# A change to a kernel

A Trainium2 kernel in raw Bass. Each change is traced through the code before it is run; then its result is given, and at the end why.

## The inputs

From the reference program:

~~~python
D_MODEL = 1024
BATCH = 1
SEQ = 1024
DEPTH = 1
DEC_BATCH = 8
DEC_SEQ = 8
PAST_LEN = 4096
PAGE_SIZE = 128
POOL_WINDOWS = (2, 4, 8, 16)
POOL_GROUPS = len(POOL_WINDOWS)
POOL_GROUP_DIM = D_MODEL // 8
POOL_DIM = POOL_GROUPS * POOL_GROUP_DIM
POOL_STATE = max(POOL_WINDOWS) - 1
N_HEADS = 8
QK_NOPE = 64
QK_ROPE = 32
QK_HEAD = QK_NOPE + QK_ROPE
V_HEAD = 64
Q_LORA = 384
KV_LORA = 256
ATTN_DIM = N_HEADS * V_HEAD
ROPE_THETA = 10000.0
SCALE = QK_HEAD ** -0.5
Q_BLOCK = 128
NEG = -1e30
N_BRANCH = 2
OFF_KV = Q_LORA
OFF_KR = OFF_KV + KV_LORA
OFF_POOL = OFF_KR + QK_ROPE
OFF_GATE = OFF_POOL + POOL_DIM
IN_COLS = OFF_GATE + N_BRANCH * D_MODEL
PEER_HEADS = 8
PEER_NKEYS = 128
PEER_EXPERTS = PEER_NKEYS * PEER_NKEYS
PEER_QDIM = 256
PEER_HALF = PEER_QDIM // 2
PEER_TOPK = 16
PEER_BLOCK = 128
EPS = 1e-6
kernel_name = 'pool_mla_peer_hybrid_step'
~~~

The reference program's inputs, by name, type and shape:

~~~text
x_prompt: float32 [1, 1024, 1024]
x_sample: float32 [8, 8, 1024]
cache_ckv: float32 [1, 320, 128, 256]
cache_krope: float32 [1, 320, 128, 32]
state_pool: float32 [1, 8, 15, 512]
page_table: int32 [8, 32]
norm1_w: float32 [1, 1024]
w_in: float32 [1, 1024, 3232]
q_lat_norm_w: float32 [1, 384]
w_q_up: float32 [1, 384, 8, 96]
kv_lat_norm_w: float32 [1, 256]
w_uk: float32 [1, 256, 8, 64]
w_uv: float32 [1, 256, 8, 64]
q_norm_w: float32 [1, 96]
k_norm_w: float32 [1, 96]
w_attn_br: float32 [1, 512, 1024]
pool_lin_w: float32 [1, 4, 128, 128]
pool_scale: float32 [1, 512]
w_pool_br: float32 [1, 512, 1024]
w_out: float32 [1, 1024, 1024]
norm2_w: float32 [1, 1024]
peer_w_q: float32 [1, 1024, 2048]
peer_keys: float32 [1, 8, 2, 128, 128]
peer_u: float32 [1, 16384, 1024]
peer_v: float32 [1, 16384, 1024]
~~~

## The kernel

This version passes the check below. Parts that the changes do not touch are left out, as marked.

~~~python
from contextlib import ExitStack
import concourse.bass as bass
from concourse import mybir
F32 = mybir.dt.float32
U32 = mybir.dt.uint32
I32 = mybir.dt.int32
ALU = mybir.AluOpType
ACT = mybir.ActivationFunctionType
AX = mybir.AxisListType.X
ds = bass.ds
D, SEQ, DB, DQ = 1024, 1024, 8, 8
P = 128
KD = D // P
NS = DB * DQ
TOK = SEQ + NS
PT = SEQ // P
H, DN, DR, DH = 8, 64, 32, 96
QL, KL = 384, 256
G, STATE = 4, 15
PAD = 16
PAGE, NPAGES, NPHYS = 128, 32, 320
GP = 4
NK, TOPK = 128, 16
# ... lines 24 to 26 left out
ROUTES = PT * H + H // 2
# ... lines 28 to 49 left out
def need(eng, sem, value):
    if value > 0:
        eng.wait_ge(sem, value)
# ... lines 53 to 58 left out
N_IDS = ROUTES * TOPK
# ... lines 60 to 65 left out
def build(nc, I, O):
    with ExitStack() as ctx:
        ar = Arena(ctx.enter_context(nc.sbuf_tensor("arena", [P, TOP], F32)))
        const = ctx.enter_context(nc.sbuf_tensor("const", [P, CONST_COLS], F32))
        C, col = {}, 0
        for name, w in CONSTS:
# ... lines 72 to 78 stand in the diff
        sem = lambda n: ctx.enter_context(nc.semaphore(n))
        ps = ctx.enter_context(nc.psum_tensor("ps", [P, 8, 512], F32))
        rt = Route(env, sem)
        ex = Experts(env, sem, ps, rt)
        groups, tile, base = [], 0, None
        for i, tiles in enumerate(GROUPS_OF):
            groups.append(paced(i, tile, tiles, base))
            base, tile = groups[-1].done_at + (2 if i else 0), tile + tiles
        assert ex.end + GROUP_WORDS <= HALO, (ex.end, HALO)
        pr = Prompt(env, ex.end, ex.spare, sem, ps, rt, ex, groups)
        pg = Pages(env, ex.end, sem, ps, base + 8)
        sm = Sample(env, pg.end, ex.end, sem, ps, pg, pr)
        assert sm.end <= HALO, (sm.end, HALO)
        assert sm.last_store() <= route_slot(PT * H)
        block = ctx.enter_context(nc.Block())
        after = groups[1:] + [None]
# ... lines 95 to 177 left out
    def after(self, name, more=0):
# ... lines 179 to 183 left out
        self.i, self.tile0, self.tiles, self.base = i, tile0, tiles, base
        self.T, self.first, self.last = tiles * P, i == 0, tile0 + tiles == PT
# ... lines 186 to 229 left out
        self.at, self.after = p.at, p.after
# ... lines 231 to 234 left out
class Prompt:
    def __init__(self, env, r0, extra, sem, ps, rt, ex, groups):
        self.nc, self.I, self.O, self.C, self.env, self.ps, self.rt, self.ex, self.groups = (
            env["nc"], env["I"], env["O"], env["C"], env, ps, rt, ex, groups)
# ... lines 239 to 242 left out
        def take(*dims):
            nonlocal w
            n = 1
            for d in dims:
                n *= d
            w += n
            return self.ar.at(w - n, P, *dims)
        self.wukT, self.qlat0, self.qrope0 = take(H, KL), take(2, H * NS), take(H * NS)
        self.us, self.uspart = take(G, DB * (STATE + DQ)), [take(DB, STATE + DQ) for _ in range(2)]
        self.rows, self.zls = take(KL + DR), take(G, NS)
# ... lines 253 to 256 left out
        (self.sq_done, self.ss_done, self.std_done, self.xn_done, self.chunk_done, self.chunk_out, self.lat_done, self.kr_out) = (
            sem("a_" + n) for n in ("sq_done", "ss_done", "std_done", "xn_done", "chunk_done", "chunk_out", "lat_done", "kr_out"))
# ... lines 259 to 262 left out
        self.v_stored, self.k_stored, self.out_stored = [sem(f"b_v_stored{s}") for s in range(2)], sem("b_k_stored"), sem("b_out_stored")
        self.kT_in, self.vv_in = [sem(f"c_kT_in{s}") for s in range(2)], sem("c_vv_in")
        (self.s_done, self.max_done, self.exp_done, self.t_done, self.t_out, self.pv_done, self.o_out, self.at_done, self.at_out) = (
            sem("c_" + n) for n in ("s", "max", "exp", "t", "t_out", "pv", "o_out", "at", "at_out"))
        self.m_in = [sem(f"e_m_in{s}") for s in range(2)]
        self.gate_done, self.branch_done, self.sig_done, self.mix_done = (sem("e_" + n) for n in ("gate", "branch", "sig", "mix"))
        self.wout_in, self.res_in = [sem(f"f_wout_in{s}") for s in range(3)], sem("f_res_in")
        (self.h_done, self.h_out, self.root2_done, self.xn2_done, self.tp_done, self.tp_out, self.rows_stored) = (
            sem("f_" + n) for n in ("h", "h_out", "root2", "xn2", "tp", "tp_out", "rows"))
        self.p_in = [sem(f"g_p_in{s}") for s in range(3)]
        self.q_done, self.q_out, self.k_done, self.k_out = (sem("g_" + n) for n in ("q", "q_out", "k", "k_out"))
        self.stored = [sem(f"g_stored{b}") for b in range(2)]
# ... lines 275 to 280 left out
    def buf(self, word, *dims, parts=P):
        return self.ar.at(self.r0 + word, parts, *dims)
# ... lines 283 to 318 left out
    def pr(self, s):
# ... lines 320 to 324 left out
    def attn(self, g):
        return self.buf(16960, g.tiles, 512)
    def attnT(self, g):
        return self.buf(18496, 4, g.T)
    def m_ring(self, s):
        return self.buf((3072, 9216)[s], 24, P)
    def sig(self, g, s):
        return self.buf(16960 + 768 * s, 2, g.T)
    def prod(self, g):
        return self.buf(6144, 2, g.T)
    def mixed(self, g):
        return self.buf(12288, KD, g.T)
    def w_out(self, k):
        return self.buf((6912, 7936, 3072, 4096, 5120, 0, 1024, 2048)[k], D)
    def x_row(self, t):
# ... lines 340 to 347 stand in the diff
        return self.buf((12288, 13440, 18496)[s], 9, P)
    def qb(self, g, s):
        return self.buf(14592 + 384 * s, g.T)
    def score_rows(self, g, s):
        return self.buf(9216 + 768 * s, g.tiles, 2, NK)
    def cols(self, g):
        return slice(g.col0, g.col0 + g.T)
# ... lines 355 to 373 left out
    def begin(self, main, g):
        sp = main.to(0 if g.first else self.groups[g.i - 1].at("s1"))
        I, cols = self.I, self.cols(g)
        if g.first:
            sp.dma_start(self.xnT(g)[:, :, 0:g.T], I["xT"][:, :, cols]).then_inc(self.x_in, 16)
# ... lines 379 to 385 stand in the diff
            self.load_item(sp, g, j)
        for s, name in enumerate(("cos", "sin")):
            sp.dma_start(self.tab(g, s)[:, 0:g.T], I[name][:, cols]).then_inc(self.tabs_in, 16)
            if g.first:
                sp.dma_start(self.tab(g, s)[:, g.T:], I[name][:, SEQ:SEQ + NS]).then_inc(self.tabs_in, 16)
        if g.first:
            sp.dma_start(self.spread[0:H], I["spread"]).then_inc(self.units_in, 16)
# ... lines 393 to 398 stand in the diff
        width = 1024 if j < 13 else 768 if j < 17 else 512
        sp.dma_start(self.slot(j % 3)[:, 0:width], src).then_inc(self.w_in[j % 3], 16)
# ... lines 401 to 405 left out
        sp = main.to(g.after("k3"))
        sp.wait_ge(self.up_done, 10 * g.i + 4)
        self.load_item(sp, g, 14)
    def keep(self, main, g):
        O, T = self.O, g.T
        sp = main.to(g.after("k3"))
# ... lines 412 to 414 left out
        sp.dma_start(O["kropeT"][:, self.cols(g)], self.krT(g)[0:DR, 0:T]).then_inc(self.out_stored, 16)
        if g.first:
            sp.dma_start(O["ckvT"][:, :, SEQ:SEQ + NS], self.cT(g)[:, :, T:]).then_inc(self.out_stored, 16)
            sp.dma_start(O["kropeT"][:, SEQ:SEQ + NS], self.krT(g)[0:DR, T:]).then_inc(self.out_stored, 16)
# ... lines 419 to 423 left out
        sp = main.to(g.after(f"v{g.tiles - 1}"))
        sp.wait_ge(self.v_done, g.tile0 + g.tiles)
        self.load_item(sp, g, 15)
        for s in range(6):
            sp = main.to(g.after(f"sk{s}", 1))
            sp.wait_ge(self.head_out, 12 * g.i + 1 + s)
            dst = self.env["kn_dram"][s * P:(s + 1) * P, self.cols(g)] if s < 4 else self.env["kr_dram"][(s - 4) * P:(s - 3) * P, self.cols(g)]
            sp.dma_start(dst, self.k_out6(g)[:, s, 0:g.T]).then_inc(self.k_stored, 16)
# ... lines 432 to 436 left out
        if g.first:
            sp.wait_ge(self.sample_out, 2)
            sp.dma_start(self.env["new_rows"], self.rows[0:NS]).then_inc(self.out_stored, 16)
        sp = main.to(g.after("q5"))
# ... lines 441 to 446 left out
    def load_key(self, sp, g, h):
        n, kT = (g.tile0 + g.tiles) * P, self.kT(h % 2)
        sp.dma_start(kT[0:DN, 0:n], self.env["kn_dram"][h * DN:(h + 1) * DN, 0:n]).then_inc(self.kT_in[h % 2], 16)
        sp.dma_start(kT[64:96, 0:n], self.env["kr_dram"][h * DR:(h + 1) * DR, 0:n]).then_inc(self.kT_in[h % 2], 16)
    def load_keys(self, main, g):
        sp = main.to(g.after("lin3", 1))
        tiles = g.tile0 + g.tiles
        sp.wait_ge(self.k_stored, 96 * (g.i + 1))
        sp.wait_ge(self.out_stored, self.outs_need(g) - (48 if g.first else 0))
# ... lines 456 to 471 left out
    def load_merge(self, main, g):
        I, last = self.I, len(g.units) - 1
        sp = main.to(g.after(f"a{last - 2}"))
        sp.wait_ge(self.s_done, g.unit0 + last + 1)
        sp.dma_start(self.m_ring(0), I["w_merge"][0]).then_inc(self.m_in[0], 16)
        sp = main.to(g.after("a_end"))
# ... lines 478 to 485 left out
        sp = main.to(g.after("branch6"))
# ... lines 487 to 489 left out
        sp = main.to(g.after("gate7"))
        sp.wait_ge(self.gate_done, KD * g.i + 8)
        for k in range(5, KD):
            sp.dma_start(self.w_out(k), I["w_out"][:, k, :]).then_inc(self.wout_in[2], 16)
        sp = main.to(g.after("branch7"))
# ... lines 495 to 501 stand in the diff
            tile = g.tile0 + t
            dst = slice(tile * P, (tile + 1) * P)
# ... lines 504 to 522 stand in the diff
        by_unit = self.env["s_dram"][0:PT * 8].rearrange("(t u) p c -> t u p c", u=8)
        for h in range(H):
            for s in range(2):
# ... lines 526 to 530 left out
            if g.first and h >= 4:
# ... lines 532 to 535 left out
            for j in range(4):
                dst = by_unit[g.tile0:g.tile0 + g.tiles, 4 * m + j, 32 * i:32 * i + 32, :].rearrange("t p c -> p t c")
                sp.dma_start(dst, self.score_rows(g, h % 2)[32 * j:32 * j + 32].rearrange("p t s k -> p t (s k)")).then_inc(self.stored[h % 2], 16)
            if h == 3:
                sp = main.to(g.after("s8", 1))
                for b in range(2):
                    sp.wait_ge(self.stored[b], 256 * g.i + 128)
        sp = main.to(g.after("s_end", 1))
        for b in range(2):
            sp.wait_ge(self.stored[b], 256 * (g.i + 1))
# ... lines 546 to 557 left out
    def pe_project(self, main, g):
# ... lines 559 to 567 left out
        for j in range(11):
# ... lines 569 to 572 left out
            if j == 7:
                pe = main.to(g.at("sum_kv"))
                pe.wait_ge(self.sq_done, 4 * i + 4)
                pe.wait_ge(self.std_done, 3 * i + 1)
# ... lines 577 to 584 left out
            for k in range(KD):
                pe = main.to(g.at(f"chunk{j}", k / KD))
                if j == 0:
                    pe.wait_ge(self.xn_done, KD * i + k + 1)
                last = t.matmul(bank, w[:, k, :], xnT[:, k, :], start=k == 0, stop=k == KD - 1)
            last.then_inc(self.chunk_done, 1)
    def pe_pick(self, pe, g, u):
# ... lines 592 to 594 left out
        if u in (0, 5):
            pe.wait_ge(self.std_done, 3 * i + (2 if u == 0 else 3))
        if u < 4:
            pick, rows = self.C["pick_pair"][:, 6 - 2 * u:14 - 2 * u], P
        elif u == 4:
            pick, rows = self.C["ones"][0:DR, 0:H], DR
        elif u < 9:
            pick, rows = self.C["pick_pair"][:, 6 - 2 * (u - 5):14 - 2 * (u - 5)], P
        else:
            pick, rows = self.C["pick_quad"][:, 4 - 4 * (u - 9):12 - 4 * (u - 9)], P
# ... lines 605 to 889 left out
    def act_heads(self, main, g):
        s, ps, i, N, T = self.nc.scalar, self.ps, g.i, g.N, g.T
        sq, raw = self.sq(g), self.raw(g)
        def square(act, u, src, rows=P):
# ... lines 894 to 918 left out
        for u in range(4):
# ... lines 920 to 924 left out
            s.activation(raw[:, u, :], bank, ACT.Copy).then_inc(self.up_out, 1)
# ... lines 926 to 931 left out
        s.activation(self.rr(g, 0)[0:H], ps[0:H, 4, 0:N], ACT.Sqrt, bias=self.C["eps"][0:H], scale=1.0 / DH).then_inc(self.root_done, 1)
        for c in range(G):
# ... lines 934 to 937 left out
            s.activation(self.zl(g)[:, c, :], ps[:, 2 + c % 2, 0:N], ACT.Copy, scale=self.C["half_scale"][:, c:c + 1]).then_inc(self.zl_done, 1)
        if g.first:
            s.drain()
            s.activation(self.zls, self.zl(g)[:, :, T:], ACT.Copy).then_inc(self.sample_out, 1)
# ... lines 942 to 949 left out
    def act_attention(self, main, g):
        s, ps, i = self.nc.scalar, self.ps, g.i
        st, n = self.stats(), len(g.units)
        def exps(u):
# ... lines 954 to 959 left out
            s.activation(self.pr(u % 2)[:, 0:width], S[:, 0:width], ACT.Exp, bias=st[:, u % 2:u % 2 + 1],
                         accum_out=st[:, 4 + u % 4:5 + u % 4]).then_inc(self.exp_done, 1)
        def copied(u, part):
# ... lines 963 to 966 left out
            s.activation(self.prT()[:, lo:hi], ps[:, 6, 0:hi - lo], ACT.Copy).then_inc(self.t_out, 1)
# ... lines 968 to 979 left out
        for q in range(g.tiles):
            act = main.to(g.after(f"at{q}"))
            act.wait_ge(self.at_done, g.tile0 + q + 1)
            s.activation(self.attnT(g)[:, :, q * P:(q + 1) * P], ps[:, 2 + q % 2, :].rearrange("p (k t) -> p k t", k=4), ACT.Copy,
                         scale=0.5).then_inc(self.at_out, 1)
    def act_merge(self, main, g):
        s, ps, i, T = self.nc.scalar, self.ps, g.i, g.T
        for d in range(KD):
# ... lines 988 to 991 left out
            s.activation(self.sig(g, d % 2), ps[:, B:B + 2, 0:T], ACT.Tanh, scale=0.5).then_inc(self.sig_done, 1)
    def act_out(self, main, g):
        s, ps, st = self.nc.scalar, self.ps, self.stats()
        for q in range(g.tiles):
            act, tile = main.to(g.after("out7", q)), g.tile0 + q
# ... lines 997 to 1003 stand in the diff
            s.activation(self.xn2T(g)[:, :, q * P:(q + 1) * P], ps[:, 2 + 2 * q:4 + 2 * q, :].rearrange("p a (b c) -> p (a b) c", b=4),
                         ACT.Copy).then_inc(self.tp_out, 1)
    def act_scores(self, main, g):
        s, ps, i, T = self.nc.scalar, self.ps, g.i, g.T
        for j in range(2 * H):
            n = 16 * i + j
            if g.first and j >= 10 and j % 2 == 0:
# ... lines 1011 to 1015 left out
            s.activation(self.qb(g, j % 2), ps[:, 2 + j % 2, 0:T], ACT.Copy).then_inc(self.q_out, 1)
# ... lines 1017 to 1030 left out
    def dve_project(self, main, g):
# ... lines 1032 to 1040 left out
        dve.wait_ge(self.std_done, 3 * i + 1)
        v.reciprocal(self.rr(g, 0), self.rr(g, 0))
        v.drain()
        for k in range(KD):
            if k == 4:
                dve = main.to(g.after("sum_x", 2))
            v.scalar_tensor_tensor(out=xnT[:, k, :], in0=xnT[:, k, :], scalar=self.C["w1"][:, k:k + 1], in1=self.rr(g, 0), op0=mul,
                                   op1=mul).then_inc(self.xn_done, 1)
        dve = main.to(g.after("chunk5"))
        dve.wait_ge(self.std_done, 3 * i + 2)
# ... lines 1051 to 1056 left out
        dve.wait_ge(self.std_done, 3 * i + 3)
# ... lines 1058 to 1066 left out
    def dve_heads(self, main, g):
# ... lines 1068 to 1089 left out
        for s in range(6):
# ... lines 1091 to 1094 left out
            if s < 4:
                dve.wait_ge(self.up_out, 8 * i + 5 + s)
                for e in range(2):
                    rows = slice(64 * e, 64 * e + 64)
                    last = v.scalar_tensor_tensor(out=qT[0:DN, 2 * s + e, :], in0=raw[rows, s, :], scalar=wqk[rows, 0:1], in1=bank[rows], op0=mul, op1=mul)
            else:
                for e in range(4):
                    rows = slice(32 * e, 32 * e + 32)
# ... lines 1103 to 1105 left out
    def windows(self, main, g):
        v, i, T, uP, us4, C = self.nc.vector, g.i, g.T, self.uP(g), self.us4, self.C
        dve = main.to(g.at("q0"))
        dve.wait_ge(self.chunk_out, 9 * i + 9)
        dve.wait_ge(self.v_stored[1], self.v_need(1, g.tile0 + g.tiles))
# ... lines 1111 to 1119 left out
        for c in range(G):
            dve = main.to(g.at(f"q{c}"))
            src, ssrc = uP[:, c, 0:PAD + T], us4[c]
            for lv in range(c + 1):
                lo, sh = (2 << lv) - 1, 1 << lv
                dst, sdst = self.part(step % 2)[:, 0:PAD + T], self.uspart[step % 2]
# ... lines 1126 to 1142 left out
    def dve_attention(self, main, g):
        v, ps, st, n = self.nc.vector, self.ps, self.stats(), len(g.units)
        def maxima(u):
# ... lines 1146 to 1150 left out
            v.tensor_reduce(out=st[:, u % 2:u % 2 + 1], in_=S[:, 0:width], axis=AX, op=ALU.max, negate=True).then_inc(self.max_done, 1)
        def finished(u):
# ... lines 1153 to 1156 left out
            v.tensor_scalar(self.attn(g)[:, q, h * DN:(h + 1) * DN], ps[:, 7, 0:DN], st[:, 2 + u % 2:3 + u % 2], None, ALU.mult).then_inc(self.o_out, 1)
# ... lines 1158 to 1173 left out
    def dve_merge(self, main, g):
        v, ps, i, T = self.nc.vector, self.ps, g.i, g.T
        prod, mixed = self.prod(g), self.mixed(g)
        for d in range(KD):
# ... lines 1178 to 1180 left out
            v.scalar_tensor_tensor(out=prod, in0=self.sig(g, d % 2), scalar=1.0, in1=ps[:, 6:8, 0:T], op0=ALU.add, op1=ALU.mult)
            v.drain()
            v.tensor_tensor(mixed[:, d, :], prod[:, 0, :], prod[:, 1, :], ALU.add).then_inc(self.mix_done, 1)
    def dve_out(self, main, g):
        v, ps, st = self.nc.vector, self.ps, self.stats()
        for q in range(g.tiles):
# ... lines 1187 to 1202 stand in the diff
            n, h = 16 * i + j, j // 2
            if g.first and j >= 10 and j % 2 == 0:
                self.rt.find(main.to(0), h - 5)
# ... lines 1206 to 1212 stand in the diff
def by_batch(ap, h):
    return ap.rearrange("p (b h q) -> p h b q", b=DB, h=H)[:, h, :, :]
class Route:
    def __init__(self, env, sem):
        self.nc, self.C, self.ids, self.gates, ar = env["nc"], env["C"], env["ids"], env["gates"], env["ar"]
        w = ROUTE_AT
        def take(*dims):
            nonlocal w
            n = 1
            for d in dims:
                n *= d
            w += n
            return ar.at(w - n, P, *dims)
        self.s, self.s2 = take(2, NK), take(2, NK)
# ... lines 1227 to 1229 left out
        self.e2, self.ef, self.ex = take(2, TOPK), take(TOPK), take(TOPK)
# ... lines 1231 to 1233 left out
        self.s_in, self.s_used, self.b_done, self.e_done, self.done = (sem("h_" + n) for n in ("s_in", "s_used", "best", "exp", "done"))
# ... lines 1235 to 1237 left out
    def softmax(self, act, u):
        act.wait_ge(self.b_done, u + 1)
        need(act, self.done, u)
        self.nc.scalar.activation(self.ex, self.best, ACT.Exp, bias=self.negb, accum_out=self.sm).then_inc(self.e_done, 1)
# ... lines 1242 to 1281 left out
    def experts(self, dve, u):
# ... lines 1283 to 1302 left out
        v.tensor_scalar(self.gates[:, u * TOPK:(u + 1) * TOPK], self.ex, self.sm, None, ALU.mult)
        v.drain().then_inc(self.done, 1)
class Experts:
    XBUF = 5
    def __init__(self, env, sem, ps, rt):
        self.nc, self.I, self.O, self.C, self.env, self.rt, ar = env["nc"], env["I"], env["O"], env["C"], env, rt, env["ar"]
        self.ids, self.gates = env["ids"], env["gates"]
        w = XREP
        def take(*dims):
            nonlocal w
            n = 1
            for d in dims:
                n *= d
# ... lines 1316 to 1333 stand in the diff
        for q in range(NU):
            at[q % self.width(q)] += 1
            self.v_count.append(at[q % self.width(q)])
# ... lines 1337 to 1339 left out
    def width(k):
        return 4 if k < PT * 128 else 2
# ... lines 1342 to 1353 left out
    def pool(self, pool):
        for k in range(SLOTS):
            if k < NU:
# ... lines 1357 to 1359 left out
                need(pool, self.u_used, k - RING + 1)
# ... lines 1361 to 1368 left out
            yield
    def sync(self, sp):
        self.rt.load(sp, 4)
# ... lines 1372 to 1393 stand in the diff
            sp.dma_start(self.O["y_prompt"][t * P:t * P + P, :], self.h[t % 2]).then_inc(self.stored[t % 2], 16)
        else:
            sp.dma_start(self.O["y_sample"], self.h[t % 2][0:NS, :]).then_inc(self.stored[t % 2], 16)
    def tensor(self, pe):
        for k in range(SLOTS):
            q = k - LAG
            if q >= 0 and (q + 1) % self.width(q) == 0:
                t, r, w = q // 128, q % 128, self.width(q)
                q0 = q - w + 1
                last = r == (127 if t < PT else 63)
                pe.wait_ge(self.diag_done, q // 16 + 1)
                if r == w - 1:
                    need(pe, self.collected, t)
# ... lines 1407 to 1411 left out
                                                   self.v_ring[:, (q0 + j) % RING, n * 512:(n + 1) * 512], start=r == w - 1, stop=last)
                        if n:
                            mm.then_inc(self.v_used[j], 1)
# ... lines 1415 to 1426 stand in the diff
        for k in range(SLOTS):
            if k == 6:
                self.rt.softmax(act, 4)
            if k < NU:
                u, s = divmod(k, TOPK)
                if s == 15 and u + 5 < ROUTES:
                    self.rt.softmax(act, u + 5)
                if s == 15:
                    act.wait_ge(self.act_in, u + 1)
                    self.nc.scalar.activation(self.th, self.th, ACT.Tanh, scale=0.7978845608028654).then_inc(self.tanh_done, 1)
            t = (k + 24) // 128
            if 1 <= t <= PT:
                for j, ahead in enumerate((24, 12, 8, 4)):
# ... lines 1440 to 1445 stand in the diff
        if t and k % 128 < 16 and s == 0:
            dve.wait_ge(self.x_set, jg - 3)
        if k == 0:
            dve.wait_ge(self.x0_in, 256)
        dve.wait_ge(self.u_in[k % RING], 16 * (k // RING + 1))
        u = self.u_ring[:, k % RING, :]
        self.nc.vector.tensor_tensor_reduce(out=u, in0=u, in1=self.xrep[jg % self.XBUF], scale=1.0, scalar=0.0, op0=ALU.mult, op1=ALU.add,
                                            accum_out=self.a[:, k // 16 % 2, k % 16:k % 16 + 1]).then_inc(self.u_used, 1)
    def gelu_in(self, c):
# ... lines 1455 to 1458 left out
        v.tensor_tensor(self.a2, a, a, ALU.mult)
# ... lines 1460 to 1466 left out
    def diagonals(self, dve, c):
# ... lines 1468 to 1472 left out
        if c >= DIAGS:
            q = 16 * (c - DIAGS) + 16
            w0 = self.width(q - 16)
            for j in range(w0):
                dve.wait_ge(self.v_used[j], self.v_count[q - w0 + j])
        v.tensor_tensor(self.diag[:, c % DIAGS, :, :].rearrange("p (s j) e -> p s j e", j=w),
                        self.C["stack"].unsqueeze(1).unsqueeze(1).to_broadcast([P, 16 // w, w, 32]),
                        self.wt.rearrange("p (j s) -> p s j", j=w).unsqueeze(3).to_broadcast([P, 16 // w, w, 32]), ALU.mult).then_inc(self.diag_done, 1)
    def collect(self, dve, t):
        w, rows = (4, P) if t < PT else (2, NS)
        for j in range(w):
            dve.wait_ge(self.v_used[j], self.tile_counts[t][j])
        dve.wait_ge(self.h_in[t % 2], 16 * (t // 2 + 1))
        h = self.h[t % 2][0:rows, :]
        self.nc.vector.tensor_tensor(h, h, self.acc[0:rows].rearrange("p a b -> p (a b)"), ALU.add).then_inc(self.collected, 1)
    def vector(self, dve):
        rt = self.rt
        rt.find(dve, 3)
        for k in range(SLOTS):
# ... lines 1492 to 1500 left out
            if u + 5 < ROUTES:
# ... lines 1502 to 1507 left out
                if s == 15:
                    rt.experts(dve, u + 5)
# ... lines 1510 to 1515 stand in the diff
    PPB = NPAGES + 1
    def __init__(self, env, w, sem, ps, first):
        self.nc, self.I, self.C, self.env, self.first, ar = env["nc"], env["I"], env["C"], env, first, env["ar"]
        def take(parts, *dims):
            nonlocal w
            n = 1
            for d in dims:
                n *= d
            w += n
            return ar.at(w - n, parts, *dims)
        self.pages, self.new_page, self.wuk = [take(P, GP, PGW) for _ in range(3)], take(P, PGW), take(P, 2, 512)
        self.cTp, self.sqp = take(P, 2, KL + P), take(P, 2, 512)
        self.krsq, self.sskr, self.ssn, self.rk = take(P, GP + 1, DR), take(P, GP + 1), take(P, GP + 1, H), take(P, GP + 1, H)
        self.scs, self.pmax = [take(P, GP + 1, NS) for _ in range(2)], take(P, NS)
# ... lines 1530 to 1535 left out
        self.latT = take(P, 2, H * NS)
# ... lines 1537 to 1539 left out
        s0 = (GP + 1) * NS
        self.maxT, self.spread = [sp[0:NS, s0:s0 + P] for sp in self.small_ps], [sp[:, s0 + P:s0 + P + NS] for sp in self.small_ps]
        assert s0 + P + NS <= 512
        self.loaded, self.new_in, self.zeroed = sem("d_loaded"), sem("d_new_in"), sem("d_zeroed")
        self.page_in = [sem(f"d_page_in{par}") for par in range(3)]
        (self.t_done, self.t_out, self.key_done, self.s_done, self.ksq_done, self.ks_done, self.kr_sq, self.norm_in, self.norm_root,
         self.scaled, self.pm_done, self.pmT_done, self.m_done, self.corr_done, self.mb_done, self.shift_done, self.exp_done,
         self.pv_done, self.acc_out, self.lat_done, self.latT_done, self.latT_out) = (sem("d_" + n) for n in (
# ... lines 1548 to 1559 left out
    def load_rope(self, sp, b, done):
        for j in range(GP):
            sp.dma_start(self.qropes[b % 2][j * DR:(j + 1) * DR, j, :], self.env["qrs_dram"][:, b * NS:(b + 1) * NS]).then_inc(done, 16)
    def load_new(self, sp, b):
        need(sp, self.pv_done, b * GROUPS)
        rows = self.env["new_rows"]
        sp.dma_start(self.new_page[0:DQ, 1:PGW], rows[b * DQ:b * DQ + DQ, :]).then_inc(self.new_in, 16)
# ... lines 1567 to 1575 left out
        sp = main.to(self.first - 6)
# ... lines 1577 to 1587 left out
    def clear(self, main, prompt):
        g, pool = self.nc.gpsimd, main.to(self.first - 6)
        pool.wait_ge(prompt.k_out, 16 * len(GROUPS_OF))
        for b in range(2):
            pool.wait_ge(prompt.stored[b], 256 * len(GROUPS_OF))
# ... lines 1593 to 1657 left out
        last = DB * GROUPS
# ... lines 1659 to 1683 left out
        last = s.activation(self.cTp[:, j % 2, 0:wide], self.tp[:, 0:wide], ACT.Copy)
# ... lines 1685 to 1706 left out
        self.nc.scalar.activation(self.corr, self.m, ACT.Exp, bias=self.negm).then_inc(self.corr_done, 1)
# ... lines 1708 to 1711 left out
    def copy_result(self, act, b):
        act.wait_ge(self.latT_done, b + 1)
        for k in range(2):
            dst = self.latT[:, k, :].rearrange("p (h t) -> p h t", h=H)[:, :, b * DQ:b * DQ + DQ]
# ... lines 1716 to 1718 left out
        last = DB * GROUPS
# ... lines 1720 to 1755 left out
    def scale(self, dve, n, at, gi):
# ... lines 1757 to 1763 left out
        v.tensor_tensor(sc[:, 0:n, :].rearrange("p a (h q) -> p (a h) q", h=H),
                        self.small_ps[gi % 2][:, 0:n * NS].rearrange("p (a q) -> p a q", q=DQ), rkb, ALU.mult).then_inc(self.scaled, 1)
# ... lines 1766 to 1792 left out
    def divide(self, dve, b):
# ... lines 1794 to 1797 left out
        v.tensor_scalar(self.lat, self.acc[:, 1:KL + 1], self.rl, None, ALU.mult).then_inc(self.lat_done, 1)
# ... lines 1799 to 1804 left out
        last = DB * GROUPS
# ... lines 1806 to 1824 left out
class Sample:
    def __init__(self, env, w, over, sem, ps, pg, pr):
        self.nc, self.I, self.C, self.env, self.pg, ar = env["nc"], env["I"], env["C"], env, pg, env["ar"]
        def take(*dims):
            nonlocal w
            n = 1
            for d in dims:
                n *= d
            w += n
            return ar.at(w - n, P, *dims)
        self.wout = take(KD, D)
        first = w - KD * D
        self.ring = [ar.at(first + s * 24 * P, P, 24, P) for s in range(2)]
        self.xnT, self.zls = take(KD, NS), take(G, NS)
        self.mixed, self.sig, self.prod = take(KD, NS), take(2, 2 * NS), take(2, 2 * NS)
# ... lines 1840 to 1850 stand in the diff
        self.res_in, self.p_in = sem("s_res_in"), [sem(f"s_p_in{s}") for s in range(2)]
        (self.uv_done, self.at_out, self.h_done, self.h_out, self.std_done, self.xn_done, self.t_done, self.t_out) = (
             sem("s_" + n) for n in ("uv", "at_out", "h", "h_out", "std", "xn", "t", "t_out"))
        n = len(GROUPS_OF)
# ... lines 1855 to 1861 stand in the diff
        env = self.env
        sp = main.to(self.AT - 12)
        sp.dma_start(self.xnT, env["xns_dram"]).then_inc(self.x_in, 16)
        sp.dma_start(self.zls, env["zls_dram"]).then_inc(self.x_in, 16)
        for s in range(2):
            sp.dma_start(self.ring[s], self.I["w_merge"][s]).then_inc(self.w_in[s], 16)
        sp = main.to(self.AT)
# ... lines 1869 to 1875 stand in the diff
            sp = main.to(self.AT + 4 + 4 * (d - 1))
            sp.wait_ge(self.branch_done, self.m0 + d - 1)
            sp.dma_start(self.ring[d % 2], self.I["w_merge"][d]).then_inc(self.w_in[d % 2], 16)
        sp = main.to(self.AT + 6 + 4 * KD - 4)
        sp.wait_ge(self.branch_done, self.m0 + KD)
        sp.dma_start(self.wout, self.I["w_out"]).then_inc(self.wout_in, 16)
# ... lines 1882 to 1889 stand in the diff
                for s in range(2):
                    sp.wait_ge(self.k_done, self.s0 + 2 * h + s + 1)
                    sp.dma_start(self.pring[s], self.I["w_peer"][2 * h + 2 + s]).then_inc(self.p_in[s], 16)
            sp.wait_ge(self.k_out, self.s0 + h + 1)
# ... lines 1894 to 1900 stand in the diff
        t, ps = self.nc.tensor, self.ps
        pe = main.to(self.AT + 1)
        pe.wait_ge(self.uv_in, 16)
        pe.wait_ge(self.pg.latT_out, DB)
        for h in range(H):
            o = (h % 2) * DN
            for k in range(2):
                last = t.matmul(ps[o:o + DN, 6, h // 2 * NS:(h // 2 + 1) * NS], self.wuv[:, k, h * DN:(h + 1) * DN], self.latT[:, k, h * NS:(h + 1) * NS],
# ... lines 1909 to 1912 left out
        for d in range(KD):
            pe = main.to(self.AT + 4 + 4 * d)
            ring, bank, branch = self.ring[d % 2], ps[:, 6 + d % 2, :], ps[:, 2 + d % 2, :]
            pe.wait_ge(self.w_in[d % 2], self.w0 + 16 * (d // 2 + 1))
            if d >= 2:
                pe.wait_ge(self.mix_done, self.m0 + d - 1)
# ... lines 1919 to 1929 left out
        pe.wait_ge(self.mix_done, self.m0 + KD)
# ... lines 1931 to 1935 left out
        pe.wait_ge(self.xn_done, 1)
# ... lines 1937 to 1940 left out
        for h in range(H):
            for s in range(2):
                pe = main.to(self.AT + 24 + 4 * KD + 4 * h + 2 * s)
                pe.wait_ge(self.p_in[s], 16 * (h + 1))
                if h:
                    pe.wait_ge(self.q_out, self.s0 + 2 * h + s - 1)
# ... lines 1947 to 1950 left out
                pe.wait_ge(self.q_out, self.s0 + 2 * h + s + 1)
                if h >= 2:
                    pe.wait_ge(self.k_out, self.s0 + h - 1)
                t.matmul(ps[0:NS, 2 + h % 2, s * P:(s + 1) * P], self.qb[:, s, :], self.pring[s][:, 8, :], start=True, stop=True).then_inc(self.k_done, 1)
    def scalar(self, main):
# ... lines 1956 to 1958 left out
        s.activation(self.attnT, ps[:, 6, 0:4 * NS].rearrange("p (a b) -> p a b", a=4), ACT.Copy, scale=0.5).then_inc(self.at_out, 1)
        for d in range(KD):
            act = main.to(self.AT + 4 + 4 * d + 2)
            act.wait_ge(self.gate_done, self.m0 + d + 1)
            if d >= 2:
                act.wait_ge(self.mix_done, self.m0 + d - 1)
            s.activation(self.sig[:, d % 2, :], ps[:, 6 + d % 2, 0:2 * NS], ACT.Tanh, scale=0.5).then_inc(self.sig_done, 1)
        act = main.to(self.AT + 6 + 4 * KD + 8)
# ... lines 1967 to 1973 stand in the diff
        for h in range(H):
            for i in range(2):
                act = main.to(self.AT + 24 + 4 * KD + 4 * h + 2 * i + 1)
                act.wait_ge(self.q_done, self.s0 + 2 * h + i + 1)
                if h:
                    act.wait_ge(self.k_done, self.s0 + 2 * h + i - 1)
                s.activation(self.qb[:, i, :], ps[:, 6 + i, 0:NS], ACT.Copy).then_inc(self.q_out, 1)
    def vector(self, main):
        v, ps = self.nc.vector, self.ps
        for d in range(KD):
            dve = main.to(self.AT + 4 + 4 * d + 4)
            dve.wait_ge(self.sig_done, self.m0 + d + 1)
            dve.wait_ge(self.branch_done, self.m0 + d + 1)
            v.scalar_tensor_tensor(out=self.prod[:, d % 2, :], in0=self.sig[:, d % 2, :], scalar=1.0, in1=ps[:, 2 + d % 2, 0:2 * NS], op0=ALU.add, op1=ALU.mult)
            v.drain()
# ... lines 1989 to 2002 stand in the diff
            if h >= 2:
                dve.wait_ge(self.stored[h % 2], self.stored0 + 32 * (h // 2))
            v.tensor_copy(self.out[0:NS, h % 2, :], ps[0:NS, 2 + h % 2, 0:2 * P]).then_inc(self.k_out, 1)
_OUTS = {"y_prompt": (SEQ, D), "y_sample": (NS, D), "ckvT": (P, 2, TOK), "kropeT": (DR, TOK),
# ... lines 2007 to 2090 left out
~~~

## The check

Each version is built for the chip and then run in the instruction-level simulator with its race detector on. The run must end, and the outputs must be finite and agree with the reference within bounds. A version can fail by a data race, a semaphore race, a deadlock, NaN or inf, wrong values, a read of memory that it has not written, or a refusal by the build. The simulator fills memory that was never written with NaN and refuses most reads of bytes that still belong to an earlier tile.

## Change 1, to the kernel above

~~~diff
--- before.py
+++ after.py
@@ -72,7 +72,7 @@
             C[name] = const[:, col:col + w]
             col += w
         env = dict(nc=nc, I=I, O=O, ar=ar, C=C, const=const, ids=ar.at(LATE, P, N_IDS).bitcast(U32), gates=ar.at(LATE + N_IDS, P, N_IDS))
-        for name, shape in (("new_rows", [NS, KL + DR]), ("s_dram", [ROUTES, P, 2 * NK]), ("h_dram", [TOK, D]), ("xn2_dram", [TOK, D]),
+        for name, shape in (("new_rows", [NS, KL + DR]), ("s_dram", [ROUTES, P, 2 * NK]), ("h_dram", [TOK, D]),
                             ("xns_dram", [P, KD, NS]), ("zls_dram", [P, G, NS]), ("qls_dram", [P, 2, H * NS]), ("qrs_dram", [DR, H * NS]),
                             ("kn_dram", [H * DN, SEQ]), ("kr_dram", [H * DR, SEQ]), ("vv_dram", [SEQ, H * DN])):
             env[name] = nc.dram_tensor(name, shape, F32, kind="Internal").ap()
@@ -340,8 +340,6 @@
         return self.buf(9216 + D * t, D)
     def xn2(self, t):
         return self.buf(15424 + D * t, D)
-    def norm2(self):
-        return self.buf(18496, D)
     def xn2T(self, g):
         return self.buf(3072, KD, g.T)
     def p_ring(self, s):
@@ -379,7 +377,9 @@
             sp.dma_start(self.xnT(g)[:, :, g.T:], I["xT"][:, :, SEQ:SEQ + NS]).then_inc(self.x_in, 16)
             sp.dma_start(self.env["const"][:, 0:CONST_COLS], I["consts"]).then_inc(self.consts_in, 16)
         else:
-            sp.wait_ge(self.rows_stored, 32 * g.tile0)
+            sp.wait_ge(self.rows_stored, 16 * g.tile0)
+            if g.i == 1:
+                sp.wait_ge(self.ex.x0_in, 256)
             sp.wait_ge(self.tp_done, g.tile0)
             sp.dma_start(self.xnT(g), I["xT"][:, :, cols]).then_inc(self.x_in, 16)
         for j in range(3):
@@ -393,6 +393,7 @@
             for c in range(G):
                 sp.dma_start(self.us4[c][:, :, 0:STATE], I["stateT"][:, c, :, :]).then_inc(self.state_in, 16)
             sp.dma_start(self.wukT[0:DN], I["w_ukT"]).then_inc(self.ukT_in, 16)
+            sp.dma_start(self.ex.w2, I["norm2"]).then_inc(self.ex.w2_in, 16)
     def load_item(self, sp, g, j):
         I = self.I
         src = (I["w_front"][j] if j < 11 else I["w_uk"] if j == 11 else I["w_uv"] if j == 12 else I["w_qu"][j - 13] if j < 17 else I["pool_lin"])
@@ -495,7 +496,6 @@
         sp.wait_ge(self.branch_done, KD * g.i + 8)
         for t in range(g.tiles):
             sp.dma_start(self.x_row(t), I["x_tok"][(g.tile0 + t) * P:(g.tile0 + t + 1) * P, :]).then_inc(self.res_in, 16)
-        sp.dma_start(self.norm2(), I["norm2"]).then_inc(self.res_in, 16)
     def keep_rows(self, main, g):
         env = self.env
         for t in range(g.tiles):
@@ -504,19 +504,18 @@
             sp = main.to(g.at(f"tp{t}"))
             sp.wait_ge(self.h_out, tile + 1)
             sp.dma_start(env["h_dram"][dst, :], self.x_row(t)).then_inc(self.rows_stored, 16)
-            sp.wait_ge(self.xn2_done, tile + 1)
-            sp.dma_start(env["xn2_dram"][dst, :], self.xn2(t)).then_inc(self.rows_stored, 16)
             if t == 0:
                 sp.wait_ge(self.h_done, g.tile0 + g.tiles)
                 for j in range(2):
                     self.load_peer(sp, g, j)
         self.load_peer(sp, g, 2)
         sp = main.to(g.at("s0"))
-        sp.wait_ge(self.rows_stored, 32 * (g.tile0 + g.tiles))
+        sp.wait_ge(self.rows_stored, 16 * (g.tile0 + g.tiles))
         if g.first:
+            sp.wait_ge(self.xn2_done, 1)
             for j in range(4):
                 for i in range(4):
-                    sp.dma_start(self.ex.xrep[j][32 * i:32 * i + 32, :], env["xn2_dram"][32 * j:32 * j + 32, :]).then_inc(self.ex.x0_in, 16)
+                    sp.dma_start(self.ex.xrep[j][32 * i:32 * i + 32, :], self.xn2(0)[32 * j:32 * j + 32, :]).then_inc(self.ex.x0_in, 16)
     def load_peer(self, sp, g, j):
         sp.dma_start(self.p_ring(j % 3), self.I["w_peer"][j]).then_inc(self.p_in[j % 3], 16)
     def keep_scores(self, main, g):
@@ -997,7 +996,7 @@
             act.wait_ge(self.h_out, tile + 1)
             s.activation(self.xn2(q), self.x_row(q), ACT.Square, accum_out=st[:, 8 + q:9 + q])
             s.drain()
-            s.activation(st[:, 12 + q:13 + q], st[:, 8 + q:9 + q], ACT.Sqrt, bias=self.C["eps"], scale=1.0 / D).then_inc(self.root2_done, 1)
+            s.activation(self.ex.rinv[:, tile:tile + 1], st[:, 8 + q:9 + q], ACT.Sqrt, bias=self.C["eps"], scale=1.0 / D).then_inc(self.root2_done, 1)
         for q in range(g.tiles):
             act, tile = main.to(g.after(f"tp{q}")), g.tile0 + q
             act.wait_ge(self.tp_done, tile + 1)
@@ -1187,16 +1186,18 @@
             dve, tile = main.to(g.after("out7", q)), g.tile0 + q
             dve.wait_ge(self.h_done, tile + 1)
             if q == 0:
-                dve.wait_ge(self.res_in, 16 * (g.tile0 + g.tiles + g.i + 1))
+                dve.wait_ge(self.res_in, 16 * (g.tile0 + g.tiles))
+                if g.first:
+                    dve.wait_ge(self.ex.w2_in, 16)
             y = self.x_row(q)
             v.tensor_tensor(y, y, ps[:, 2 + 2 * q:4 + 2 * q, :].rearrange("p a b -> p (a b)"), ALU.add).then_inc(self.h_out, 1)
         for q in range(g.tiles):
             dve, tile = main.to(g.at(f"tp{q}")), g.tile0 + q
             dve.wait_ge(self.root2_done, tile + 1)
-            r = st[:, 12 + q:13 + q]
+            r = self.ex.rinv[:, tile:tile + 1]
             v.reciprocal(r, r)
             v.drain()
-            v.scalar_tensor_tensor(out=self.xn2(q), in0=self.x_row(q), scalar=r, in1=self.norm2(), op0=ALU.mult, op1=ALU.mult).then_inc(self.xn2_done, 1)
+            v.scalar_tensor_tensor(out=self.xn2(q), in0=self.x_row(q), scalar=r, in1=self.ex.w2, op0=ALU.mult, op1=ALU.mult).then_inc(self.xn2_done, 1)
     def dve_scores(self, main, g):
         v, ps, i = self.nc.vector, self.ps, g.i
         for j in range(2 * H):
@@ -1206,7 +1207,7 @@
             dve = main.to(g.after(f"s{j + 1}" if j + 1 < 2 * H else "s_end"))
             dve.wait_ge(self.k_done, n + 1)
             if j == 0:
-                dve.wait_ge(self.rows_stored, 32 * (g.tile0 + g.tiles))
+                dve.wait_ge(self.rows_stored, 16 * (g.tile0 + g.tiles))
             if j % 2 == 0 and (g.i or h >= 2):
                 dve.wait_ge(self.stored[h % 2], 256 * g.i + 64 * (h // 2))
             v.tensor_copy(self.score_rows(g, h % 2)[:, :, j % 2, :], ps[:, 4 + j % 2, 0:g.T].rearrange("p (t k) -> p t k", t=g.tiles)).then_inc(self.k_out, 1)
@@ -1316,18 +1317,18 @@
             w += n
             return ar.at(w - n, P, *dims)
         self.xrep = [take(D) for _ in range(self.XBUF)]
-        self.xt = take(D)
+        self.w2 = take(D)
         self.u_ring = take(RING, D)
         self.spare = w
         self.v_ring = take(RING, D)
         self.diag = take(DIAGS, 16, 32)
         self.h = [take(D) for _ in range(2)]
-        self.a, self.a2, self.th, self.wt = take(2, 16), take(16), take(16), take(16)
+        self.a, self.a2, self.th, self.wt, self.rinv = take(2, 16), take(16), take(16), take(16), take(PT + 1)
         self.end = w
         self.acc = ps[:, 0:2, :]
         self.u_in, self.v_in = [sem(f"i_u_in{j}") for j in range(RING)], [sem(f"i_v_in{j}") for j in range(RING)]
         self.u_used, self.v_used = sem("i_u_used"), [sem(f"i_v_used{j}") for j in range(4)]
-        self.x0_in, self.xt_in, self.x_set, self.h_in = sem("i_x0_in"), sem("i_xt_in"), sem("i_x_set"), [sem(f"i_h_in{b}") for b in range(2)]
+        self.x0_in, self.w2_in, self.x_one, self.x_set, self.h_in = sem("i_x0_in"), sem("i_w2_in"), sem("i_x_one"), sem("i_x_set"), [sem(f"i_h_in{b}") for b in range(2)]
         self.act_in, self.tanh_done, self.diag_done, self.collected = (sem("i_" + n) for n in ("act_in", "tanh", "diag", "collected"))
         self.stored = [sem(f"i_stored{b}") for b in range(2)]
         self.v_count, at, self.tile_counts = [], [0] * 4, []
@@ -1372,22 +1373,22 @@
         for k in range(SLOTS):
             if k < NU and k % TOPK == 4 and 5 <= k // TOPK + 5 < ROUTES:
                 self.rt.load(sp, k // TOPK + 5)
+            if k == 0:
+                self.load_rows(sp, 0)
             t, r = divmod(k, 128)
             if r == 80 and t < PT:
-                rows = P if t + 1 < PT else NS
-                need(sp, self.x_set, 4 * t)
-                sp.dma_start(self.xt[0:rows], self.env["xn2_dram"][(t + 1) * P:(t + 1) * P + rows, :]).then_inc(self.xt_in, 16)
+                self.load_rows(sp, t + 1)
             t, r = divmod(k - LAG, 128)
-            if 0 <= t <= PT and r == 40:
-                rows = P if t < PT else NS
-                need(sp, self.stored[t % 2], 16 * (t // 2))
-                sp.dma_start(self.h[t % 2][0:rows, :], self.env["h_dram"][t * P:t * P + rows, :]).then_inc(self.h_in[t % 2], 16)
             if 1 <= t <= PT and r == 10:
                 self.store(sp, t - 1)
             yield
         self.store(sp, PT)
         for b in range(2):
             sp.wait_ge(self.stored[b], 16 * ((PT + 2 - b) // 2))
+    def load_rows(self, sp, t):
+        rows = P if t < PT else NS
+        need(sp, self.stored[t % 2], 16 * (t // 2))
+        sp.dma_start(self.h[t % 2][0:rows, :], self.env["h_dram"][t * P:t * P + rows, :]).then_inc(self.h_in[t % 2], 16)
     def store(self, sp, t):
         sp.wait_ge(self.collected, t + 1)
         if t < PT:
@@ -1415,12 +1416,10 @@
             yield
     def replicate(self, act, jg):
         t, j = divmod(jg, 4)
-        act.wait_ge(self.xt_in, 16 * t)
-        if jg >= self.XBUF:
-            t0, j0 = divmod(jg - self.XBUF, 4)
-            act.wait_ge(self.u_used, 128 * t0 + 112 + 4 * j0 + 4)
-        for i in range(4):
-            last = self.nc.scalar.activation(self.xrep[jg % self.XBUF][32 * i:32 * i + 32, :], self.xt[32 * j:32 * j + 32, :], ACT.Copy)
+        act.wait_ge(self.x_one, jg - 3)
+        x = self.xrep[jg % self.XBUF]
+        for i in range(1, 4):
+            last = self.nc.scalar.activation(x[32 * i:32 * i + 32, :], x[0:32, :], ACT.Copy)
         last.then_inc(self.x_set, 1)
     def scalar(self, act):
         self.rt.softmax(act, 3)
@@ -1440,6 +1439,13 @@
                     if k == 128 * t - ahead and j < (4 if t < PT else 2):
                         self.replicate(act, 4 * t + j)
             yield
+    def normalise(self, dve, jg):
+        t, j = divmod(jg, 4)
+        dve.wait_ge(self.h_in[t % 2], 16 * (t // 2 + 1))
+        rows = slice(32 * j, 32 * j + 32)
+        self.nc.vector.drain()
+        self.nc.vector.scalar_tensor_tensor(out=self.xrep[jg % self.XBUF][0:32, :], in0=self.h[t % 2][rows, :], scalar=self.rinv[rows, t:t + 1],
+                                            in1=self.w2[rows, :], op0=ALU.mult, op1=ALU.mult).then_inc(self.x_one, 1)
     def dot(self, dve, k):
         t, m, j, s = self.place(k)
         jg = 4 * t + j
@@ -1510,6 +1516,11 @@
             t, r = divmod(k - LAG, 128)
             if 1 <= t <= PT and r == 2:
                 self.collect(dve, t - 1)
+            t = (k + 24) // 128
+            if 1 <= t <= PT:
+                for j, ahead in enumerate((24, 12, 8, 4)):
+                    if k == 128 * t - ahead and j < (4 if t < PT else 2):
+                        self.normalise(dve, 4 * t + j)
             yield
         self.collect(dve, PT)
 class Pages:
@@ -1840,11 +1851,11 @@
         self.attnT, self.st = take(4, NS), take(2)
         self.end = w
         w = over
-        self.wuv, self.x, self.w2, self.xn = take(2, 512), take(D), take(D), take(D)
+        self.wuv, self.x, self.xn = take(2, 512), take(D), take(D)
         self.pring = [take(9, P) for _ in range(2)]
         self.xn2T, self.qb, self.out = take(KD, NS), take(2, NS), take(2, 2 * NK)
         assert w <= pg.over, (w, pg.over)
-        self.latT = pg.latT
+        self.latT, self.w2, self.r = pg.latT, pr.ex.w2, pr.ex.rinv[0:NS, PT:PT + 1]
         self.AT = pg.group(DB * GROUPS + 1)[5] + 6
         self.ps = ps
         self.uv_in, self.x_in, self.wout_in = sem("s_uv_in"), sem("s_x_in"), sem("s_wout_in")
@@ -1855,7 +1866,7 @@
         self.gate_done, self.branch_done, self.sig_done, self.mix_done, self.w_in = pr.gate_done, pr.branch_done, pr.sig_done, pr.mix_done, pr.m_in
         self.q_done, self.q_out, self.k_done, self.k_out = pr.q_done, pr.q_out, pr.k_done, pr.k_out
         self.stored, self.rows_stored = pr.stored, pr.rows_stored
-        self.m0, self.w0, self.s0, self.stored0, self.rows0 = KD * n, 64 * n, 16 * n, 256 * n, 32 * PT
+        self.m0, self.w0, self.s0, self.stored0, self.rows0 = KD * n, 64 * n, 16 * n, 256 * n, 16 * PT
     def last_store(self):
         return self.AT + 24 + 4 * KD + 4 * H + 1
     def sync(self, main):
@@ -1869,7 +1880,6 @@
         sp.wait_ge(self.pg.latT_out, DB)
         sp.dma_start(self.wuv, self.I["w_uv"]).then_inc(self.uv_in, 16)
         sp.dma_start(self.x[0:NS], self.I["x_tok"][SEQ:SEQ + NS, :]).then_inc(self.res_in, 16)
-        sp.dma_start(self.w2, self.I["norm2"]).then_inc(self.res_in, 16)
         for s in range(2):
             sp.dma_start(self.pring[s], self.I["w_peer"][s]).then_inc(self.p_in[s], 16)
         for d in range(2, KD):
@@ -1882,8 +1892,6 @@
         sp = main.to(self.AT + 6 + 4 * KD + 12)
         sp.wait_ge(self.h_out, 1)
         sp.dma_start(env["h_dram"][SEQ:SEQ + NS, :], self.x[0:NS]).then_inc(self.rows_stored, 16)
-        sp.wait_ge(self.xn_done, 1)
-        sp.dma_start(env["xn2_dram"][SEQ:SEQ + NS, :], self.xn[0:NS]).then_inc(self.rows_stored, 16)
         for h in range(H):
             sp = main.to(self.AT + 24 + 4 * KD + 4 * h + 4)
             if h + 1 < H:
@@ -1894,7 +1902,7 @@
             i, m = h % 4, h // 4
             for j in range(2):
                 sp.dma_start(env["s_dram"][PT * 8 + 2 * m + j, 32 * i:32 * i + 32, :], self.out[32 * j:32 * j + 32, h % 2, :]).then_inc(self.stored[h % 2], 16)
-        sp.wait_ge(self.rows_stored, self.rows0 + 32)
+        sp.wait_ge(self.rows_stored, self.rows0 + 16)
         for b in range(2):
             sp.wait_ge(self.stored[b], self.stored0 + H // 2 * 32)
     def tensor(self, main):
@@ -1967,7 +1975,7 @@
         act.wait_ge(self.h_out, 1)
         s.activation(self.xn[0:NS], self.x[0:NS], ACT.Square, accum_out=self.st[0:NS, 0:1])
         s.drain()
-        s.activation(self.st[0:NS, 1:2], self.st[0:NS, 0:1], ACT.Sqrt, bias=self.C["eps"][0:NS], scale=1.0 / D).then_inc(self.std_done, 1)
+        s.activation(self.r, self.st[0:NS, 0:1], ACT.Sqrt, bias=self.C["eps"][0:NS], scale=1.0 / D).then_inc(self.std_done, 1)
         act = main.to(self.AT + 6 + 4 * KD + 15)
         act.wait_ge(self.t_done, 1)
         s.activation(self.xn2T.rearrange("p a b -> p (a b)"), ps[:, 4, :], ACT.Copy).then_inc(self.t_out, 1)
@@ -1989,14 +1997,14 @@
             v.tensor_tensor(self.mixed[:, d, :], self.prod[:, d % 2, 0:NS], self.prod[:, d % 2, NS:2 * NS], ALU.add).then_inc(self.mix_done, 1)
         dve = main.to(self.AT + 6 + 4 * KD + 7)
         dve.wait_ge(self.h_done, 1)
-        dve.wait_ge(self.res_in, 32)
+        dve.wait_ge(self.res_in, 16)
         x = self.x[0:NS]
         v.tensor_tensor(x, x, ps[0:NS, 2:4, :].rearrange("p a b -> p (a b)"), ALU.add).then_inc(self.h_out, 1)
         dve = main.to(self.AT + 6 + 4 * KD + 10)
         dve.wait_ge(self.std_done, 1)
-        v.reciprocal(self.st[0:NS, 1:2], self.st[0:NS, 1:2])
-        v.drain()
-        v.scalar_tensor_tensor(out=self.xn[0:NS], in0=x, scalar=self.st[0:NS, 1:2], in1=self.w2[0:NS], op0=ALU.mult, op1=ALU.mult).then_inc(self.xn_done, 1)
+        v.reciprocal(self.r, self.r)
+        v.drain()
+        v.scalar_tensor_tensor(out=self.xn[0:NS], in0=x, scalar=self.r, in1=self.w2[0:NS], op0=ALU.mult, op1=ALU.mult).then_inc(self.xn_done, 1)
         for h in range(H):
             dve = main.to(self.AT + 24 + 4 * KD + 4 * h + 4)
             dve.wait_ge(self.k_done, self.s0 + 2 * h + 2)
~~~

### Trace

**Step 1, hunks in order.**
1. `xn2_dram` is dropped from `env`.
2. `Prompt.norm2` (word 18496) is dropped.
3. `begin`: `rows_stored` need becomes 16 per tile; group 1 also waits `x0_in` 256.
4. First group loads `norm2` into `ex.w2`, semaphore `w2_in`.
5. The `norm2` load on `res_in` is dropped.
6. `keep_rows`: the xn2 store and its `xn2_done` wait go; `xrep[0..3]` now come from SBUF `xn2(0)`.
7. `act_out`: the root goes to `ex.rinv[:, tile]`.
8. `dve_out`: `res_in`, `w2_in`, `rinv` and `w2` replace the old names.
9. `dve_scores`: count 16.
10. `Experts`: `xt` becomes `w2`; `rinv` of 9 words; `x_one` and `w2_in` replace `xt_in`.
11. `sync`: `load_rows` at k = 0 and at r = 80.
12. `replicate`: waits `x_one`, copies partitions 0–31 to the other three blocks.
13. `normalise`, called from `vector`.
14. `Sample`: `w2` and `r` borrowed from Experts, counts halved, xn2 store gone.

**Step 2, stale names.** Do any printed readers of `xn2_dram`, `norm2()`, `xt` or `xt_in` remain? `keep_rows`, `sync`, `replicate` and Sample are all rewritten. `pr.ex` exists because `Prompt.__init__` stores `self.ex`, and Sample receives `pr`. `self.w2` is set in Sample's constructor before its use in `vector`.

**Step 3, row counts.** `rows_stored` gets one 16 per prompt tile, so after PT = 8 tiles it holds 128. `rows0 = 16 * PT` = 128, and the Sample adds one store for 144, matching `rows0 + 16`. `begin` with `16 * g.tile0` asks for every earlier row. `res_in` gets one DMA per tile, so `16 * (tile0 + tiles)` is exact. In Sample only `x` still uses its `res_in`, and 16 is full.

**Step 4, `w2`.** Its bytes are the old `xt`, before `self.spare`, so Prompt's spare takes do not touch them. The first DVE reader waits `w2_in` 16 in `dve_out` of group 0. Later DVE readers, Sample included, follow that wait on the same queue. No printed line writes it again.

**Step 5, the removed `xn2_done` wait.** It used to precede `load_peer(.., 2)` into words 18496–19648. What could still be read there? `norm2` is gone. `attnT` begins at 18496 and feeds the merge; the loop waits `h_done` for all tiles, and those matmuls follow the merge. Rings 0 and 1 lie at 12288–14592 over `mixed`, whose readers are the output matmuls, again behind `h_done`. Closed for the printed buffers.

**Step 6, `xrep` from `xn2(0)`.** The source is words 15424–16448. SP waits `xn2_done` 1, which fires when tile 0 has been written. Sixteen DMAs post 256, and `dot` waits `x0_in` 256 at k = 0. Does anything overwrite the source first? With three tiles at most (the 768-word strides), `qb` spans 14592–15360, `score_rows` 9216–10752, and peer rings end at 14592 or start at 18496. Group 1's loads are behind `if g.i == 1: sp.wait_ge(self.ex.x0_in, 256)`. Its compute starts from `x_in` data; the first waits of that compute are left out. The DMAs move 32 partitions per copy with leading-dim slices, which is legal.

**Step 7, `rinv`.** ACT writes column `tile` and posts `root2_done`; DVE waits, inverts in place, drains, uses it. Columns differ per tile; Sample uses column 8 on 64 partitions. The Trainium skill warns that a `[P,1]` scalar read just after its write on the same engine can be stale; `v.drain()` stands between, and `normalise` drains as well.

**Step 8, `load_rows` source.** Tile 0 at k = 0: group 0's rows are waited on by SP at `s0`, before slot 0 in program order. Tile 1 at k = 80, tile 4 at 464, tile 8 at 976. These are the slots where xn2 rows were formerly fetched. For tile 8 the Sample's last store must be at or before `route_slot(64)`; route 64 loads at k = 16·59 + 4 = 948, below 976, and SP waits `rows_stored` 144 at that last store.

**Step 9, `h` slots and the wait on `stored`.** Load of tile 2 needs `stored[0]` 16, from `store(0)` at k = LAG + 138, while the load is at k = 208. Tile 8: store(6) at LAG + 906, load at 976. Could SP wait on its own later store? Only if LAG ≥ 70. LAG's value is left out. Tile 1 needs 0. This is the main open number.

**Step 10, `h_in`.** Tile t waits `16 * (t // 2 + 1)`: tile 0 gives 16 on slot 0, tile 2 gives 32, tile 8 gives 80, which is five loads (0, 2, 4, 6, 8). Each reload waits for the store after `collect`, so two loads of one slot never fly together. `collect(t)` adds into `h` only long after `normalise(t)` has read it, with many instructions, drains among them, between on the same queue. The data is still the plain residual row at normalisation.

**Step 11, `xrep` reuse.** Buffer jg % 5. jg = 4 at k = 104 writes buffer 4, fresh. jg = 5 at k = 116 writes buffer 0, whose last dot by the old formula is k = 115. jg = 6 at 120 against last dot 119; jg = 7 at 124 against 123. Middle: jg = 16 at k = 488 takes buffer 1, held by jg = 11, ended at 383. Last: jg = 33 at 1012 takes buffer 3, held by jg = 28, ended at 1011. The dot's exact place in `vector` is left out, but `normalise` stands at the iteration's end. The drain puts those dots complete before the write, and before `x_one`, so removing ACT's `u_used` wait leaves its writes ordered too.

**Step 12, counts and circles.** After jg the value of `x_one` is jg − 3: 1 for jg = 4, 30 for jg = 33. ACT waits exactly that, and `x_set` keeps the same count for `dot`. Can ACT and DVE block each other? The calls sit at k % 16 = 8, 4, 8, 12, and ACT's printed softmax and tanh work is at s = 15, issued in earlier iterations. DVE's `normalise` needs the SP load 24 slots earlier. No circle appears.

**Step 13, legality.** In `normalise` both SBUF inputs and the scalar start on partition 32j, so no mismatched input quadrants; only the output starts at 0, which the lanes' start partitions permit as the former copies did across quadrants. ACT copies from partition 0 to 32, 64, 96 do not overlap their source. All is F32, so 9 extra words need only 4-byte alignment.

**Step 14, space.** `ex.end` grows by 9 words, 36 bytes. The total cannot be formed because RING, DIAGS and HALO are left out. Sample gives back 1024 words. Semaphores rise by one; the full count cannot be formed either. `h[0]` filled at k = 0 lies beyond `v_ring` and `diag`; Prompt's spare takes sum to 5232 words in the printed lines and serve group 0, issued before slot 0.

**Step 15, weighing.** No certain fault was found. Residual risks are LAG against 70 (a hang), then the 36-byte growth against the asserts. The riskiest new access is `normalise` overwriting `xrep[..][0:32]` one slot after its last dot, closed by `self.nc.vector.drain()` and the `x_one` wait. The forecast is that the version should pass.

Verdict before the run: it passes the check (chance of passing: 84 in 100).

### Result

The version passed the check. It also gave the right result on a Trainium2 chip.

## Why change 1 passed

A near version failed with a data race:

~~~text
RaceCondition: Single-core race (core 0)
WRITE(arena) without proper synchronization with prior op READ(arena) which is DVE instruction #989, but this WRITE is only synchronized with DVE instructions through #987.
Prior Instruction I-29954 : DVE TENSOR_TENSOR_REDUCE wait:S[i_u_in3]>=240 out=[dt.float32@arena_set+9216:[[52400, 128], [1, 1024]], dt.float32@arena_set+26131:[[52400, 128], [1, 1]]] in=[dt.float32@arena_set+9216:[[52400, 128], [1, 1024]], dt.float32@arena_set:[[52400, 128], [1, 1024]], 0, 1] isa_opcode=174 verify=True op_name=TENSOR_TENSOR_REDUCE rd1_en=True subdim=0 shape=CustomDveShape.TTSS imm2=0.0 row=1 perf_max=0 stateful=False 
[cut]
~~~

From that version to this one:

~~~diff
--- before.py
+++ after.py
@@ -1444,4 +1444,5 @@
         dve.wait_ge(self.h_in[t % 2], 16 * (t // 2 + 1))
         rows = slice(32 * j, 32 * j + 32)
+        self.nc.vector.drain()
         self.nc.vector.scalar_tensor_tensor(out=self.xrep[jg % self.XBUF][0:32, :], in0=self.h[t % 2][rows, :], scalar=self.rinv[rows, t:t + 1],
                                             in1=self.w2[rows, :], op0=ALU.mult, op1=ALU.mult).then_inc(self.x_one, 1)
~~~

The risk is in `normalise`. It overwrites partitions 0–31 of `self.xrep[jg % self.XBUF]`, which `dot` reads on the same engine until, at the closest, one slot earlier.

The near version lacks only `self.nc.vector.drain()` before the `scalar_tensor_tensor`, and it raced. The message's read is a TENSOR_TENSOR_REDUCE over 1024 words at arena offset 0, with `i_u_in3` at 240. Offset 0 is `xrep[0]`: five buffers and `w2` put `u_ring` at 6144, so 9216 is ring slot 3. With eight slots, which the offset 26131 fits, 240 gives k = 14·8 + 3 = 115. That is the last dot on buffer 0. `normalise` for jg = 5 refills that buffer at k = 116.

The writer's name is cut. It is likely this DVE write, ordered only through #987 while the read is #989.

The rule comes from the message: a later DVE write is not ordered behind an earlier DVE read by queue order alone. The PSUM page says drain waits for the engine to go fully idle. The Vector page measures same-engine read-after-write only, not this write-after-read.

With the drain, `x_one` also covers those dots. ACT's copies into the other 96 partitions therefore need no `u_used` wait. What the near version does on a chip is not run.

The trace in hindsight. The forecast was right. Step 11 decided it: buffer 0 is refilled at k = 116 after its last dot at k = 115, and the drain orders the two. The message shows the same dot.

Step 12 is false in "ACT's printed softmax and tanh work is at s = 15": `if k == 6: self.rt.softmax(act, 4)` is at s = 6, and `softmax(act, 3)` precedes the loop. No circle follows from either.

Step 9 left LAG open; its bound of 70 recounts correctly, and the completed run settles it. Step 14's space and semaphore totals are settled by the build. Steps 6, 8 and 11 leaned on left-out lines: group 1's compute waits, the pacing, and the place of `dot` in `vector`.

To carry over. When a refill moves onto the engine that also reads the old contents, and the old semaphore wait on those reads is dropped, compute the last read and first overwrite of each buffer and look for a drain or completion wait between them.
